# A change to a kernel

A Trainium2 kernel in raw Bass. Each change is traced through the code before it is run; then its result is given, and at the end why.

## The inputs

From the reference program:

~~~python
D_MODEL = 2048
BATCH = 1
SEQ = 512
DEPTH = 1
CTX_LEN = 256
GRID_W = 64
ROPE_BASE = 10000.0
EPS = 1e-6
NEG = -1e30
BLOCK = 128
MLA_HEADS = 8
MLA_NOPE = 128
MLA_ROPE = 64
MLA_V = 128
MLA_Q_RANK = 512
MLA_KV_RANK = 512
MLA_WIDTH = MLA_HEADS * MLA_V
SWA_HEADS = 16
SWA_KV_HEADS = 4
SWA_GROUP = SWA_HEADS // SWA_KV_HEADS
SWA_HEAD_DIM = 64
SWA_WIDTH = SWA_HEADS * SWA_HEAD_DIM
SWA_KV_WIDTH = SWA_KV_HEADS * SWA_HEAD_DIM
WINDOW = 128
IN_SPLITS = (MLA_Q_RANK, MLA_KV_RANK, MLA_ROPE, MLA_WIDTH,
             SWA_WIDTH, SWA_KV_WIDTH, SWA_KV_WIDTH, SWA_WIDTH,
             D_MODEL, D_MODEL)
IN_WIDTH = 512 + 512 + 64 + 1024 + 1024 + 256 + 256 + 1024 + 2 * D_MODEL
kernel_name = "hybrid_mla_swa_sink_gated_dit_block"
_drawn_inputs = setup_inputs
def setup_inputs(seed: int = 0) -> dict:
    key = jax.random.key(seed)
    ks = jax.random.split(key, 20)
    D = D_MODEL
    def nrm(k, shape, fan_in):
        return jax.random.normal(k, shape, jnp.float32) * (fan_in ** -0.5)
    return {
        "x": jax.random.normal(ks[0], (BATCH, SEQ, D), jnp.float32),
        "c": jax.random.normal(ks[1], (BATCH, D), jnp.float32),
        "ctx": jax.random.normal(ks[2], (BATCH, CTX_LEN, D), jnp.float32),
        "c_ctx": jax.random.normal(ks[3], (D,), jnp.float32),
        "w_ada": nrm(ks[4], (DEPTH, D, 3 * D), D),
        "b_ada": 0.02 * jax.random.normal(ks[5], (DEPTH, 3 * D), jnp.float32),
        "norm_g": 1.0 + 0.02 * jax.random.normal(ks[6], (DEPTH, D), jnp.float32),
        "w_in": nrm(ks[7], (DEPTH, D, IN_WIDTH), D),
        "b_in": 0.02 * jax.random.normal(ks[8], (DEPTH, IN_WIDTH), jnp.float32),
        "q_norm_g": 1.0 + 0.02 * jax.random.normal(ks[9], (DEPTH, MLA_Q_RANK), jnp.float32),
        "kv_norm_g": 1.0 + 0.02 * jax.random.normal(ks[10], (DEPTH, MLA_KV_RANK), jnp.float32),
        "w_uq": nrm(ks[11], (DEPTH, MLA_Q_RANK, MLA_HEADS * (MLA_NOPE + MLA_ROPE)), MLA_Q_RANK),
        "w_ukv": nrm(ks[12], (DEPTH, MLA_KV_RANK, MLA_HEADS * (MLA_NOPE + MLA_V)), MLA_KV_RANK),
        "sink": jax.random.normal(ks[13], (DEPTH, SWA_HEADS), jnp.float32),
        "w_branch_a": nrm(ks[14], (DEPTH, MLA_WIDTH, D), MLA_WIDTH),
        "w_branch_b": nrm(ks[15], (DEPTH, SWA_WIDTH, D), SWA_WIDTH),
        "w_out": nrm(ks[16], (DEPTH, D, D), D),
        "final_g": 1.0 + 0.02 * jax.random.normal(ks[17], (D,), jnp.float32),
    }
def setup_inputs(seed=0):
    import zlib
    import numpy as np
    out = dict(_drawn_inputs(seed))
    spreads = {}
    factors = {'b_ada': 5.177,
     'norm_g': 8.0,
     'b_in': 7.587,
     'q_norm_g': 8.0,
     'kv_norm_g': 8.0,
     'sink': 8.0,
     'final_g': 2.826}
    for name, (base, spread) in spreads.items():
        noise = np.random.default_rng([zlib.crc32(name.encode()), seed]).standard_normal(out[name].shape)
        drawn = base * np.exp(spread * noise) if base else spread * noise
        out[name] = __import__('jax').numpy.asarray(drawn.astype(out[name].dtype))
    for name, factor in factors.items():
        out[name] = (out[name] * factor).astype(out[name].dtype)
    return out
~~~

## The kernel

This version passes the check below. Parts that the changes do not touch are left out, as marked.

~~~python
import concourse.bass as bass
from concourse import mybir
from contextlib import ExitStack
F32 = mybir.dt.float32
F32R = mybir.dt.float32r
ALU = mybir.AluOpType
ACT = mybir.ActivationFunctionType
AX = mybir.AxisListType
P = 128
D = 2048
SEQ, CTX = 512, 256
TOK = SEQ + CTX
# ... lines 13 to 17 left out
MLA_HEADS, NOPE, ROPE = 8, 128, 64
MLA_SCALE = float(NOPE + ROPE) ** -0.5
SWA_HEADS, KV_GROUPS, HD = 16, 4, 64
# ... lines 21 to 31 left out
U_Q = U_REST + 2 * 5
U_SWA = U_Q + 4
U_MLA = U_SWA + KV_GROUPS * 8 - 4
U_MG = U_MLA + MLA_HEADS * 4
# ... lines 36 to 57 left out
def build(nc, xT_d, x_d, cT_d, gate_w_d, pair_d, b_adaT_d, b_gate_d, norm_gT_d, stream_d, biasT_d, qn_gT_d, kvn_gT_d,
          sink_d, final_g_d, cos_d, sin_d, rot_d, ident_d, masks_d, out_d):
    es = ExitStack()
    with es:
        base = (nc.sbuf_base + 63) // 64 * 64
        KB = 1024
        def at(name, off_kb, shape, dt=F32):
            return nc.alloc_sbuf_tensor_at(name, shape, dt, offset=base + int(off_kb * KB))
        def sem(name):
            return es.enter_context(nc.semaphore(name))
# ... lines 68 to 82 left out
        D0 = 105
# ... lines 84 to 114 left out
        masks_f = at("masks_f", D0 + 13, [P, 2, P])
        ckv = at("ckv", D0 + 0, [P, RT, TOK])
        cq = at("cq", D0 + 12, [P, RT, SEQ])
        kpe_hi = at("kpe_hi", D0 + 20, [P, TOK], F32R)
        kpe_lo = at("kpe_lo", D0 + 23, [P, TOK], F32R)
        ks_f = at("ks_f", D0 + 26, [P, 2, TOK])
        vT_f = at("vT_f", D0 + 32, [P, 2, TOK])
        kraw = at("kraw", D0 + 38, [P, 2, TOK])
        krot = at("krot", D0 + 44, [P, SEQ])
        nsq_kv = at("nsq_kv", D0 + 46, [P, RT, TOK])
        nsq_q = at("nsq_q", D0 + 58, [P, RT, SEQ])
        nrstd = at("nrstd", D0 + 46, [P, 2, TOK])
        q_st = at("q_st", D0 + 38, [P, GROUP, SEQ], F32R)
        k_hi2 = at("k_hi2", D0 + 46, [P, TOK], F32R)
        k_lo2 = at("k_lo2", D0 + 49, [P, TOK], F32R)
        v_st = at("v_st", D0 + 52, [P, QB + CB, P], F32R)
        spt_hi = at("spt_hi", D0 + 55, [P, 5, GROUP, P], F32R)
        spt_lo = at("spt_lo", D0 + 65, [P, 5, GROUP, P], F32R)
        sprob = at("sprob", D0 + 75, [P, 2, 5 * P + 1])
        q_hiT = at("q_hiT", D0 + 100.25, [P, SEQ], F32R)
        s_gate = at("s_gate", D0 + 82.25, [P, 2, SEQ])
# ... lines 136 to 141 stand in the diff
        qn_hi = at("qn_hi", D0 + 0, [P, SEQ], F32R)
        qn_lo = at("qn_lo", D0 + 2, [P, SEQ], F32R)
        qr_st = at("qr_st", D0 + 4, [P, SEQ], F32R)
        kn_hi = at("kn_hi", D0 + 6, [P, TOK], F32R)
        kn_lo = at("kn_lo", D0 + 9, [P, TOK], F32R)
        v_hi = at("v_hi", D0 + 12, [P, QB + CB, P], F32R)
        v_lo = at("v_lo", D0 + 15, [P, QB + CB, P], F32R)
        qrf = at("qrf", D0 + 18, [64, SEQ])
        ckv_hi = at("ckv_hi", D0 + 26, [P, RT, TOK], F32R)
        ckv_lo = at("ckv_lo", D0 + 38, [P, RT, TOK], F32R)
        cq_hi = at("cq_hi", D0 + 50, [P, RT, SEQ], F32R)
        cq_lo = at("cq_lo", D0 + 58, [P, RT, SEQ], F32R)
        pt_hi = at("pt_hi", D0 + 66, [P, QB + CB, SEQ], F32R)
        pt_lo = at("pt_lo", D0 + 78, [P, QB + CB, SEQ], F32R)
        prob = at("prob", D0 + 96, [P, 2, TOK])
        a_gate = at("a_gate", D0 + 90, [P, SEQ])
        a_stage = at("a_stage", D0 + 92, [P, 2, SEQ], F32R)
        A = at("A", D0 + 0, [P, 2, 8, SEQ], F32R)
        B = at("B", D0 + 32, [P, 2, 8, SEQ], F32R)
        m_f = at("m_f", D0 + 64, [P, KT, SEQ])
        sg_a = at("sg_a", D0 + 96, [P, SEQ])
# ... lines 163 to 174 left out
        spill_b = nc.dram_tensor("spill_b", [8, P, 2, SEQ], F32, kind="Internal").ap()
        spill_gate = nc.dram_tensor("spill_gate", [4, 2, 512], F32, kind="Internal").ap()
        ps = es.enter_context(nc.psum_tensor("ps", [P, 8, 512], F32))
        def two_banks(b):
            return ps[:, b:b + 2, :].rearrange("p b n -> p (b n)")
        def sems(names):
            return [sem(n) for n in names.split()]
        raw_full = [sem(f"raw_full{s}") for s in range(RAWS)]
        w_hi_done, w_lo_done, w_used = sems("w_hi_done w_lo_done w_used")
        const_in, x_in, late_in, y_in, a_in, b_in = sems("const_in x_in late_in y_in a_in b_in")
        c_in, gate_w_in, gate_spilled, gate_rows_in = sems("c_in gate_w_in gate_spilled gate_rows_in")
        const_made, const_r, nbias_made, silu_exp, silu_step, silu_hi, silu_ready = sems(
            "const_made const_r nbias_made silu_exp silu_step silu_hi silu_ready")
        ada_row_ready, ada_col_ready, ada_col_out, scale_made = sems("ada_row_ready ada_col_ready ada_col_out scale_made")
        sq_made, sq_added, x_root, x_rstd, x_normed = sems("sq_made sq_added x_root x_rstd x_normed")
        h_made, h_hi_done, h_ready = sems("h_made h_hi_done h_ready")
        z_bank_free, z_rest_out, k_rot_ready, k_step, k_roped = sems("z_bank_free z_rest_out k_rot_ready k_step k_roped")
        kpe_hi_done, kpe_lo_done, v_T_ready, v_T_out = sems("kpe_hi_done kpe_lo_done v_T_ready v_T_out")
        n_sq, n_sum, n_root, n_rstd, n_scaled, n_hi, n_lo = sems("rank_squared rank_summed rank_root rank_rstd rank_scaled rank_hi rank_lo")
        swa_q_out, swa_q_rotated, swa_q_step, swa_q_mixed, swa_q_hi, swa_q_lo = sems("swa_q_out swa_q_rotated swa_q_step swa_q_mixed swa_q_hi swa_q_lo")
        swa_k_hi, swa_k_lo, swa_v_hi, swa_v_lo = sems("swa_k_hi swa_k_lo swa_v_hi swa_v_lo")
        swa_s, swa_max, swa_negmax, swa_exp, swa_inv, swa_prob = sems("swa_scores swa_max swa_negmax swa_exp swa_inv swa_prob")
        swa_pT, swa_pT_hi, swa_pT_lo, swa_out, swa_out_low, swa_out_free = sems("swa_probT swa_probT_hi swa_probT_lo swa_out swa_out_low swa_out_free")
        swa_gate_z, swa_gate_exp, swa_gate_step, swa_gated, swa_gated_hi, swa_gated_lo, swa_spilled = sems(
            "swa_gate_z swa_gate_exp swa_gate_step swa_gated swa_gated_hi swa_gated_lo swa_spilled")
        mla_v_proj, mla_qr_proj = sem("mla_v_proj"), sem("mla_qr_proj")
        mla_qk_hi, mla_qk_lo, mla_qr_out, mla_q_rotated, mla_q_step, mla_q_mixed, mla_qr_hi, mla_qr_lo = sems(
            "mla_qk_hi mla_qk_lo mla_qr_out mla_q_rotated mla_q_step mla_q_mixed mla_qr_hi mla_qr_lo")
        mla_v_out, mla_v_T, mla_v_hi, mla_v_lo = sems("mla_v_out mla_v_T mla_v_hi mla_v_lo")
        mla_s, mla_max, mla_negmax, mla_exp, mla_inv, mla_prob = sems("mla_scores mla_max mla_negmax mla_exp mla_inv mla_prob")
        mla_pT, mla_pT_hi, mla_pT_lo, mla_out = sems("mla_probT mla_probT_hi mla_probT_lo mla_out")
        mla_gate_z, mla_gate_exp, mla_gate_step, mla_free, mla_gated_hi, mla_gated_lo, mla_spilled = sems(
            "mla_gate_z mla_gate_exp mla_gate_step mla_free mla_gated_hi mla_gated_lo mla_spilled")
        mg_exp, mg_step, mg_mixed, mg_free = sems("merge_exp merge_step merge_mixed merge_free")
        g_hi_done, g_lo_done, g_used = sems("gate_w_hi_done gate_w_lo_done gate_w_used")
        m_hi_done, m_ready, gate_row_ready, gate_bc_sum, gate_ready = sems("m_hi_done m_ready gate_row_ready gate_bc_sum gate_ready")
        o_free, o_added, o_squared, o_ms, o_root, o_inv, o_final, stored = sems("out_free out_added out_squared out_ms out_root out_inv out_final stored")
        def vT_of(g):
            return vT_f[:, g // 2, :].rearrange("p (k n) -> p k n", n=P)[:, :, 64 * (g % 2):64 * (g % 2) + 64]
        def key_blocks(b):
            return list(range(max(b - 1, 0), min(b + 1, QB - 1) + 1)) + list(range(QB, QB + CB))
        def w_parts(u):
            w = w_slot(u)[0]
            return (w_hi_third[:, :], w_lo_third[:, :]) if w == 2 else (w_hi[:, w, :], w_lo[:, w, :])
        def z_out(t):
            ctx = {0: ps[:, 4, 0:CTX], 2: ps[:, 7, 0:CTX]}.get(t % 4)
            return ps[:, (3, 5, 6, 0, 3, 5, 6, 1)[t], :], ctx
        block = es.enter_context(nc.Block())
        @block.sync
        def _(sp):
            sp.dma_start(cT, cT_d).then_inc(c_in, 16)
            for u in range(RAWS):
                sp.dma_start(raw[:, u, :], stream_d[u]).then_inc(raw_full[u], 16)
            consts = [(pair, pair_d), (b_ada, b_adaT_d), (norm_g, norm_gT_d), (bias, biasT_d), (qn_g, qn_gT_d),
                      (kvn_g, kvn_gT_d), (sink, sink_d), (ident[:, :], ident_d), (rot[:, :], rot_d),
                      (masks_f[:, :, :], masks_d), (cos[:, :], cos_d), (sin[:, :], sin_d)]
            for dst, src in consts:
                sp.dma_start(dst, src).then_inc(const_in, 16)
            def load(u, s):
                sp.wait_ge(w_lo_done, u - (RAWS - 1))
                sp.dma_start(raw[:, s, :], (stream_d[u] if isinstance(u, int) else stream_d[bass.ds(u, 1)].rearrange("u p n -> (u p) n"))).then_inc(raw_full[s], 16)
            def spill(dst, stage, hi_done, lo_done, n, spilled):
                sp.wait_ge(hi_done, n)
                sp.wait_ge(lo_done, n)
                sp.dma_start(dst.rearrange("t p v n -> (t p) v n"), stage.bitcast(F32)).then_inc(spilled, 16)
            for u in range(RAWS, 12):
                load(u, u % RAWS)
                if u % 2 == 0:
                    k = 2 * (u - RAWS)
                    sp.dma_start(xT[:, k:k + 4, :], xT_d[:, k:k + 4, :]).then_inc(x_in, 16)
            n_loop = (U_SWA + AHEAD) // RAWS
            with sp.Fori(3, n_loop) as r:
                for s in range(RAWS):
                    load(r * RAWS + s, s)
            for u in range(n_loop * RAWS, U_SWA + AHEAD):
                load(u, u % RAWS)
            for g in range(KV_GROUPS):
# ... lines 252 to 258 stand in the diff
            with sp.Fori(0, MLA_HEADS - 1) as h:
                head_loads(h, range(4))
                spill(spill_a[bass.ds(h, 1)], a_stage[:, :, :], mla_gated_hi, mla_gated_lo, h + 1, mla_spilled)
            head_loads(MLA_HEADS - 1, range(3))
            sp.wait_ge(swa_spilled, 9 * 16)
            sp.wait_ge(w_used, U_MG - 2)
            for v in range(2):
                sp.dma_start(B[:, v, :, :].bitcast(F32), spill_b[:, :, v, :].rearrange("t p n -> p t n")).then_inc(b_in, 16)
            head_loads(MLA_HEADS - 1, [3])
            spill(spill_a[MLA_HEADS - 1:MLA_HEADS], a_stage[:, :, :], mla_gated_hi, mla_gated_lo, MLA_HEADS, mla_spilled)
            sp.wait_ge(mla_spilled, 8 * 16)
            sp.wait_ge(mla_out, MLA_HEADS)
            def merge_loads(r):
                for j in range(4):
                    for i in range(6):
                        if i < 4:
                            n = r * 16 + (4 * j + i)
                            sp.wait_ge(g_lo_done, n + 1)
                            sp.dma_start(g_w[:, :], gate_w_d[n] if isinstance(n, int) else
                                         gate_w_d[bass.ds(n, 1)].rearrange("u p n -> (u p) n")).then_inc(gate_w_in, 16)
                        c = AHEAD + 6 * j + i
                        load(U_MG + c + r * 24, (U_MG + c) % RAWS)
                        if isinstance(r, int) and j == 0 and i < 4:
                            if i == 3:
                                sp.wait_ge(mla_spilled, 9 * 16)
                            for t in (2 * i, 2 * i + 1):
                                sp.dma_start(A[:, :, t, :].bitcast(F32), spill_a[t]).then_inc(a_in, 16)
                sp.wait_ge(gate_row_ready, r + 2)
                sp.dma_start(spill_gate[r] if isinstance(r, int) else spill_gate[bass.ds(r, 1)].rearrange("c v n -> (c v) n"),
                             gate_row[:, :]).then_inc(gate_spilled, 16)
            merge_loads(0)
            with sp.Fori(1, 4) as r:
                merge_loads(r)
            sp.wait_ge(w_used, U_OUT - 1)
            sp.wait_ge(gate_spilled, 5 * 16)
            sp.dma_start(gate_rows[:, :].rearrange("v (c n) -> v c n", n=512), spill_gate.rearrange("c v n -> v c n")).then_inc(gate_rows_in, 16)
            sp.dma_start(gate_bc[:, :], b_gate_d).then_inc(late_in, 16)
            sp.dma_start(fin_g[:, :], final_g_d).then_inc(late_in, 16)
            sp.wait_ge(w_used, U_OUT)
            sp.dma_start(y[:, :, :], x_d.rearrange("(t p) d -> p t d", p=P)).then_inc(y_in, 16)
            with sp.Fori(0, (U_END - U_OUT - AHEAD) // RAWS) as r:
# ... lines 300 to 303 left out
            for t in range(QB):
                sp.wait_ge(o_final, t + 1)
                sp.dma_start(out_d[t * P:(t + 1) * P, :], y[:, t, :]).then_inc(stored, 16)
            sp.wait_ge(stored, QB * 16)
        @block.gpsimd
        def _(g):
            def split_lo(u, s, w):
                g.wait_ge(w_hi_done, u + 1)
                g.tensor_tensor(w_lo[:, w, :], raw[:, s, :], w_hi[:, w, :].bitcast(F32), ALU.subtract).then_inc(w_lo_done, 1)
# ... lines 313 to 329 left out
        def _(pe):
            mm = nc.tensor.matmul
            PASS = ((w_hi, 0), (w_hi, 1), (w_lo, 0))
            def ada_unit(u, a, bank):
                pe.wait_ge(w_lo_done, u + 1)
                for half in range(2):
                    for lo, wt in enumerate(w_parts(u)):
# ... lines 337 to 346 left out
            def proj(w, kts, lat, ctx, k0=0, parts=None):
                for k in kts:
                    kk = k - k0
                    for n, (wt, lo) in enumerate(PASS):
# ... lines 351 to 467 left out
            def swa_filler(g, s):
                shares = 2 if g < KV_GROUPS - 1 else 4
                f, part = s // shares, s % shares
                u = U_SWA + 8 * g + f
# ... lines 472 to 479 left out
                ks = range((f % 2) * 8 + part * (8 // shares), (f % 2) * 8 + (part + 1) * (8 // shares))
                ins = proj(u % WS, ks, ps[:, 7, :], None, (f % 2) * 8)
                if part == shares - 1:
# ... lines 483 to 491 left out
            def swa_values(g, b):
# ... lines 493 to 495 left out
                for half, pt in enumerate((spt_hi, spt_lo)):
                    pe.wait_ge((swa_pT_hi, swa_pT_lo)[half], g * 16 + 4 * b + 4)
                    for k, kb in enumerate(blocks):
# ... lines 499 to 522 left out
            def mla_proj(u, w, passes):
                for out, c0, mhi, mlo in passes:
                    for k in range(RT):
                        for n, (wt, lo) in enumerate(PASS):
# ... lines 527 to 529 left out
            def mla_scores(h, s):
# ... lines 531 to 535 left out
                for c0, c1 in ((0, SEQ), (SEQ, TOK)):
                    for n, (qq, kk) in enumerate(parts):
# ... lines 538 to 550 left out
            with pe.Fori(0, MLA_HEADS) as h:
# ... lines 552 to 564 left out
                def values(half):
                    cols = slice(half * 256, half * 256 + 256)
                    for p, (vv, pt) in enumerate(((v_hi, pt_hi), (v_lo, pt_hi), (v_hi, pt_lo))):
# ... lines 568 to 574 left out
                kv_proj(P, 2).then_inc(mla_v_proj, 1)
                kv_proj(0, 0).then_inc(w_used, 1)
                pe.wait_ge(mla_v_out, h + 1)
                for k in range(QB + CB):
                    ins = nc.tensor.transpose(two_banks(4)[:, k * P:k * P + P], prob[:, 0, k * P:k * P + P], ident[:, :])
                ins.then_inc(mla_v_T, 1)
                pe.wait_ge(mla_free, h + 1)
                pe.wait_ge(swa_out_free, 17)
                pe.wait_ge(n_lo, 2 * RT)
                pe.wait_ge(w_lo_done, h * 4 + (u0 + 2))
                q_proj(P, 6).then_inc(mla_qr_proj, 1)
                pe.wait_ge(mla_v_lo, h + 1)
                q_proj(0, 4).then_inc(w_used, 1)
                pe.wait_ge(mla_qr_out, h + 1)
                mm(ps[:, 5, :], rot[0:64, :], qrf[:, :], start=True, stop=True).then_inc(mla_q_rotated, 1)
                filler(0, 4)
                pe.wait_ge(mla_qk_lo, h * 2 + 2)
                pe.wait_ge(mla_qr_lo, h + 1)
                mla_scores(h, 0)
                for s in range(QB - 1):
                    mla_scores(h, s + 1)
                    filler(*((4, 8), (8, 12), (12, 14))[s])
                    mla_transpose(h, s)
                values(0)
# ... lines 599 to 605 stand in the diff
                    u0 = U_MG + 6 * j
                    b0 = 4 * (j % 2)
                    def gate_tile(i):
                        k = 4 * j + i
                        pe.wait_ge(g_lo_done, r * 16 + (k + 2))
                        mm(ps[0:2, 6, :], silu_r[:, k, 0:2], g_hi[:, :], start=k == 0, stop=False)
                        mm(ps[0:2, 6, :], silu_r[:, k, 0:2], g_lo[:, :], start=False, stop=k == KT - 1).then_inc(g_used, 1)
                    pe.wait_ge(mg_free, r * 4 + (j + 1))
# ... lines 614 to 619 stand in the diff
                        pe.wait_ge((b_in, a_in)[i], (32, 8 * 16)[i])
                        pe.wait_ge(w_lo_done, r * 24 + (u0 + 4 + i + 1))
                        for k in range(8):
                            for n, (wt, lo) in enumerate(PASS):
                                ins = mm(ps[:, 3 - i, :], wt[:, i, k * P:k * P + P], x[:, lo, k, :],
                                         start=k == 0 and n == 0, stop=k == 7 and n == 2)
                        ins.then_inc(w_used, 1)
            pe.wait_ge(mg_free, KT + 2)
            pe.wait_ge(gate_rows_in, 16)
            for c in range(4):
                mm(ps[:, 4 + c, :], ones[0:2, :], gate_rows[:, c * 512:c * 512 + 512], start=True, stop=True).then_inc(gate_bc_sum, 1)
            with pe.Fori(0, 2) as r:
                for par in range(2):
                    if par:
                        pe.wait_ge(gate_ready, 4)
                    for c in range(8):
                        pe.wait_ge(w_lo_done, U_OUT + par * 8 + c + 1 + r * 16)
                        for half in range(2):
                            k = 2 * c + half
                            if par == 0:
                                pe.wait_ge(m_ready, k + 1)
# ... lines 641 to 651 left out
        def _(act):
            def split_hi(c, off=0, per=0):
                if per == 0:
                    act.wait_ge(raw_full[c % RAWS], (c // RAWS + 1) * 16)
                    if w_slot(c)[1] > 0:
                        act.wait_ge(w_used, w_slot(c)[1])
                    act.copy(w_parts(c)[0], raw[:, c % RAWS, :]).then_inc(w_hi_done, 1)
                else:
                    act.wait_ge(raw_full[c % RAWS], (off * (per // RAWS) + (c // RAWS + 1)) * 16)
                    act.wait_ge(w_used, off * per + (c - 1))
                    act.copy(w_hi[:, c % WS, :], raw[:, c % RAWS, :]).then_inc(w_hi_done, 1)
# ... lines 663 to 666 left out
            split_hi(0)
# ... lines 668 to 680 left out
            for u in range(1, U_S + 1):
                split_hi(u)
# ... lines 683 to 702 left out
            split_hi(U_S + 1)
# ... lines 704 to 715 left out
            for t in range(EARLY):
                split_hi(U_S + t + 2)
                z_tile_out(t, U_S + t + 1)
            for t in range(EARLY, 8):
                u = U_Z + 2 * (t - EARLY)
                split_hi(u + 2)
                z_tile_out(t, u + 2)
                split_hi(u + 3)
# ... lines 724 to 727 left out
            for t in range(5):
                u = U_REST + 2 * t
                split_hi(u + 2)
# ... lines 731 to 737 left out
                split_hi(u + 3)
# ... lines 739 to 747 left out
            split_hi(U_Q + 2)
# ... lines 749 to 752 left out
            split_hi(U_Q + 3)
            split_hi(U_Q + 4)
            act.wait_ge(w_used, U_Q + 4)
            biased(qf2[:, 1, :], ps[:, 4, :], bias[:, B_SWA + 1:B_SWA + 2]).then_inc(swa_q_out, 1)
            split_hi(U_Q + 5)
# ... lines 758 to 789 left out
            def swa_gated_hi_of(g, j):
                act.wait_ge(swa_gated, 2 * g + j + 1)
                act.wait_ge(swa_spilled, (2 * g + j + 1) * 16)
                act.copy(s_stage[:, 0, :], b_T[:, j, :]).then_inc(swa_gated_hi, 1)
            for part in (0, 1):
                swa_keys(0, part)
            for j in range(2):
                swa_queries(0, 0, j)
            swa_softmax(0, 0)
            swa_keys(0, 2)
            for j in range(2):
                swa_queries(0, 1, j)
            swa_values_hi(0)
            for g in range(KV_GROUPS):
                last = g == KV_GROUPS - 1
                shares = 4 if last else 2
                for s in range(16):
                    b, n = s // GROUP, s % GROUP
                    nb = len(key_blocks(b))
                    if s < 15:
                        swa_softmax(g, s + 1)
# ... lines 811 to 817 stand in the diff
                            if j == 0:
# ... lines 819 to 824 stand in the diff
                            swa_values_hi(g)
                    act.wait_ge(swa_pT, g * 16 + s + 1)
                    act.copy(spt_hi[:, 0:nb, n, :], two_banks(4)[:, 0:nb * P].rearrange("p (k n) -> p k n", n=P)).then_inc(swa_pT_hi, 1)
                    if s == 15 and not last:
                        swa_softmax(g + 1, 0)
                        swa_keys(g + 1, 2)
                        for j in range(2):
                            swa_queries(g + 1, 1, j)
                    if s in (13, 14) and not last:
                        if s == 13:
                            swa_keys(g + 1, 0)
# ... lines 836 to 842 stand in the diff
                        act.wait_ge(swa_k_lo, 3 * KV_GROUPS)
                        act.copy(ckv_hi[:, s - 4, :], ckv[:, s - 4, :]).then_inc(n_hi, 1)
                    if s == (7 if last else 11):
                        swa_gate_exp_of(g, 0)
                    if s == 15:
                        swa_gate_exp_of(g, 1)
# ... lines 849 to 856 stand in the diff
                if s >= 2:
                    act.wait_ge(mla_pT, h * QB + (s - 1))
                act.activation(prob[:, s % 2, :], two_banks(2 * (s % 2))[:, 0:TOK], ACT.Exp,
                               bias=neg_max[:, s % 2:s % 2 + 1], scale=MLA_SCALE,
                               accum_out=row_sum[:, s % 2:s % 2 + 1]).then_inc(mla_exp, 1)
            with act.Fori(0, MLA_HEADS) as h:
                u0 = U_MLA
                act.wait_ge(mla_v_proj, h + 1)
                act.copy(prob[:, 0, :], two_banks(2)[:, 0:TOK]).then_inc(mla_v_out, 1)
                act.wait_ge(w_used, h * 4 + (u0 + 1))
                act.copy(kn_hi[:, :], two_banks(0)[:, 0:TOK]).then_inc(mla_qk_hi, 1)
                act.wait_ge(mla_v_T, h + 1)
                act.copy(v_hi[:, :, :], two_banks(4)[:, 0:TOK].rearrange("p (k n) -> p k n", n=P)).then_inc(mla_v_hi, 1)
                split_hi(u0 + 2, h, 4)
                act.wait_ge(mla_qr_proj, h + 1)
                act.copy(qrf[:, :], ps[0:64, 6, :]).then_inc(mla_qr_out, 1)
                act.wait_ge(w_used, h * 4 + (u0 + 2))
                act.copy(qn_hi[:, :], ps[:, 4, :]).then_inc(mla_qk_hi, 1)
                act.wait_ge(mla_q_mixed, h + 1)
                act.copy(qr_st[0:64, :], qrf[:, :]).then_inc(mla_qr_hi, 1)
                split_hi(u0 + 3, h, 4)
                mla_softmax(h, 0)
                for s in range(QB):
                    if s < QB - 1:
# ... lines 881 to 886 stand in the diff
                act.wait_ge(mla_gate_z, h + 1)
                act.activation(prob[:, 1, 0:SEQ], a_gate[:, :], ACT.Exp, scale=-1.0).then_inc(mla_gate_exp, 1)
# ... lines 889 to 895 stand in the diff
                    u0 = U_MG + 6 * j
                    def gate_hi(i):
                        k = 4 * j + i
                        act.wait_ge(gate_w_in, (r * 16 + (k + 1)) * 16)
                        act.wait_ge(g_used, r * 16 + k) if k else act.wait_ge(gate_row_ready, r + 1)
                        act.copy(g_hi[:, :], g_w[:, :]).then_inc(g_hi_done, 1)
                    gate_hi(0)
                    split_hi(u0 + 2, r, 24)
                    gate_hi(1)
                    for i, sg in enumerate((sg_a, sg_b)):
# ... lines 906 to 911 stand in the diff
                                       bias=nbias[:, bass.ds(r * 8 + (B_MG + 2 * j + i), 1)]).then_inc(mg_exp, 1)
                        if i == 0:
                            split_hi(u0 + 3, r, 24)
                            gate_hi(2)
                            split_hi(u0 + 4, r, 24)
                            gate_hi(3)
                    if j == 3:
                        act.wait_ge(g_used, r * 16 + 16)
                        act.wait_ge(gate_spilled, (r + 1) * 16)
                        act.copy(gate_row[:, :], ps[0:2, 6, :]).then_inc(gate_row_ready, 1)
                    split_hi(u0 + 6, r, 24)
                    split_hi(u0 + 7, r, 24)
            act.wait_ge(w_used, U_OUT)
            for k in range(KT):
                act.wait_ge(mg_free, k + 3)
                act.copy(m_hi[:, k, :], m_f[:, k, :]).then_inc(m_hi_done, 1)
            def out_chunk(r, par, last):
                for c in range(8):
                    if not (last and c >= 6):
                        split_hi(U_OUT + par * 8 + c + 2, r, 16)
                for t in range(QB):
# ... lines 933 to 946 left out
        def _(dve):
            tt, ts, stt = dve.tensor_tensor, dve.tensor_scalar, dve.scalar_tensor_tensor
            def f(ap):
                return ap.bitcast(F32)
# ... lines 951 to 954 left out
            dve.memset(row_inv, 0.0).then_inc(mla_free, 1)
            dve.memset(tok_ms, 0.0).then_inc(mg_free, 2)
            dve.memset(tok_inv, 0.0).then_inc(o_free, 2 * QB)
            dve.memset(sumsq, 0.0).then_inc(swa_spilled, 16)
            dve.memset(shift, 0.0).then_inc(mla_spilled, 16)
# ... lines 960 to 970 left out
            tt(silu_parts[:, :, :, 1], silu_c, f(silu_parts[:, :, :, 0]), ALU.subtract).then_inc(silu_ready, 1)
            def split_lo(u):
                dve.wait_ge(w_hi_done, u + 1)
                tt(w_parts(u)[1], raw[:, u % RAWS, :], f(w_parts(u)[0]), ALU.subtract).then_inc(w_lo_done, 1)
# ... lines 975 to 982 left out
            def h_lo_of(k):
                dve.wait_ge(h_hi_done, k + 1)
                tt(h_lo[:, k, :], xT[:, k, 0:SEQ], f(h_hi[:, k, :]), ALU.subtract)
                tt(hc_lo[:, k, :], xT[:, k, SEQ:TOK], f(hc_hi[:, k, :]), ALU.subtract).then_inc(h_ready, 1)
# ... lines 987 to 1010 left out
            for t in range(3):
# ... lines 1012 to 1020 left out
                if t == 0:
                    dve.wait_ge(kpe_hi_done, 1)
                    dve.wait_ge(k_roped, 1)
                    tt(kpe_lo[0:64, :], kraw[0:64, 0, :], f(kpe_hi[0:64, :]), ALU.subtract)
                    tt(kpe_lo[64:P, :], kraw[0:64, 0, :], f(kpe_hi[0:64, :]), ALU.subtract).then_inc(kpe_lo_done, 1)
# ... lines 1026 to 1061 left out
            def swa_keys_lo(g, part):
                rows, c = slice(64 * (g % 2), 64 * (g % 2) + 64), K_PARTS[part]
                dve.wait_ge(swa_k_hi, 3 * g + part + 1)
                tt(k_lo2[0:64, c], ks_f[rows, g // 2, c], f(k_hi2[rows, c]), ALU.subtract)
                tt(k_lo2[64:P, c], ks_f[rows, g // 2, c], f(k_hi2[rows, c]), ALU.subtract).then_inc(swa_k_lo, 1)
            def swa_queries_lo(g, part, j):
# ... lines 1068 to 1070 left out
                tt(q_st[64:P, 2 * j, c], qf2[0:64, j, c], f(q_st[0:64, 2 * j, c]), ALU.subtract)
                tt(q_st[64:P, 2 * j + 1, c], qf2[64:P, j, c], f(q_hiT[64:P, c]), ALU.subtract).then_inc(swa_q_lo, 1)
            def swa_block_out(blk):
                g, b = blk // QB, blk % QB
                dve.wait_ge(swa_out_low, blk + 1)
                if g and b == 0:
                    dve.wait_ge(swa_gated_lo, 2 * g)
                for odd in range(2):
                    ins = tt(b_T[64 * odd:64 * odd + 64, :, b * P:b * P + P],
# ... lines 1080 to 1082 left out
            def swa_values_lo(g):
                dve.wait_ge(swa_v_hi, g + 1)
                tt(v_st[:, :, 64:P], vT_of(g), f(v_st[:, :, 0:64]), ALU.subtract).then_inc(swa_v_lo, 1)
# ... lines 1086 to 1097 left out
            def swa_gated_of(g, j):
# ... lines 1099 to 1101 left out
                tt(b_T[:, j, :], b_T[:, j, :], s_gate[:, j, :], ALU.mult).then_inc(swa_gated, 1)
            def swa_gated_lo_of(g, j):
                dve.wait_ge(swa_gated_hi, 2 * g + j + 1)
                tt(s_stage[:, 1, :], b_T[:, j, :], f(s_stage[:, 0, :]), ALU.subtract).then_inc(swa_gated_lo, 1)
# ... lines 1106 to 1116 left out
            for g in range(KV_GROUPS):
                last = g == KV_GROUPS - 1
                for s in range(16):
# ... lines 1120 to 1125 left out
                    if s in ((7, 15) if last else (11, 15)):
                        j = int(s == 15)
                        c = B_SWA + 4 * g + 2 + j
                        u = U_SWA + 8 * g + (0 if last else 4) + 2 * j + 2
                        dve.wait_ge(w_used, u)
                        ts(s_gate[:, j, :], ps[:, 7, :], bias[:, c:c + 1], None, ALU.add).then_inc(swa_gate_z, 1)
                    if n == 0 and g * 4 + b >= 1:
                        swa_block_out(g * 4 + b - 1)
                        if s == 0:
                            swa_values_lo(g)
                    dve.wait_ge(swa_pT_hi, g * 16 + s + 1)
                    tt(spt_lo[:, 0:nb, n, :], two_banks(4)[:, 0:nb * P].rearrange("p (k n) -> p k n", n=P),
                       f(spt_hi[:, 0:nb, n, :]), ALU.subtract).then_inc(swa_pT_lo, 1)
                    if s == 15 and not last:
                        swa_unit(g + 1, 0)
                        swa_keys_lo(g + 1, 2)
                        for j in range(2):
                            swa_queries_lo(g + 1, 1, j)
                    if s in ROTATE and not last:
                        swa_rope(2 * g + 2 + ROTATE.index(s))
                    if g and s == 0:
                        swa_gate_of(g - 1, 1, (1, 2))
                        swa_gated_of(g - 1, 0)
                    if g and s == 1:
# ... lines 1150 to 1156 stand in the diff
                        swa_gate_of(g, 0, (p,))
                    if s == 15 and not last:
                        swa_gate_of(g, 1, (0,))
                    if s in (13, 14) and not last:
                        if s == 13:
                            swa_keys_lo(g + 1, 0)
                        swa_queries_lo(g + 1, 0, s - 13)
            for k in range(RT):
                dve.wait_ge(n_hi, k + 1)
                tt(ckv_lo[:, k, :], ckv[:, k, :], f(ckv_hi[:, k, :]), ALU.subtract).then_inc(n_lo, 1)
            swa_block_out(KV_GROUPS * QB - 1)
            for k in range(RT):
# ... lines 1169 to 1179 stand in the diff
                normalise(n, s % 2, prob[:, s % 2, :], mla_exp, mla_inv, mla_prob)
            with dve.Fori(0, MLA_HEADS) as h:
                u0 = U_MLA
                rope_cos, rope_sin = prob[0:64, 1, 0:SEQ], a_gate[0:64, :]
                dve.wait_ge(mla_qk_hi, h * 2 + 1)
                tt(kn_lo[:, :], two_banks(0)[:, 0:TOK], f(kn_hi[:, :]), ALU.subtract).then_inc(mla_qk_lo, 1)
                dve.wait_ge(mla_v_hi, h + 1)
# ... lines 1187 to 1192 stand in the diff
                tt(qrf[:, :], rope_cos, rope_sin, ALU.add).then_inc(mla_q_mixed, 1)
                dve.wait_ge(mla_qk_hi, h * 2 + 2)
                tt(qn_lo[:, :], ps[:, 4, :], f(qn_hi[:, :]), ALU.subtract).then_inc(mla_qk_lo, 1)
                dve.wait_ge(mla_qr_hi, h + 1)
                tt(qr_st[64:P, :], qrf[:, :], f(qr_st[0:64, :]), ALU.subtract).then_inc(mla_qr_lo, 1)
                mla_unit(h, 0)
                for s in range(QB):
                    if s < QB - 1:
                        mla_unit(h, s + 1)
                    dve.wait_ge(mla_pT_hi, h * QB + (s + 1))
                    tt(pt_lo[:, :, s * P:s * P + P], two_banks(4)[:, 0:TOK].rearrange("p (k n) -> p k n", n=P),
                       f(pt_hi[:, :, s * P:s * P + P]), ALU.subtract).then_inc(mla_pT_lo, 1)
                dve.wait_ge(w_used, h * 4 + (u0 + 4))
                ts(a_gate[:, :], ps[:, 7, :], bias[:, bass.ds(h + B_MLA, 1)], None, ALU.add).then_inc(mla_gate_z, 1)
                e = prob[:, 1, 0:SEQ]
                dve.wait_ge(mla_gate_exp, h + 1)
                sigmoid_of(e, h * 3, mla_gate_step)
                tt(a_gate[:, :], a_gate[:, :], e, ALU.mult).then_inc(mla_gate_step, 1)
                dve.wait_ge(mla_gate_step, h * 3 + 3)
                dve.wait_ge(mla_out, h + 1)
                tt(a_gate[:, :], ps[:, 6, :], a_gate[:, :], ALU.mult).then_inc(mla_free, 1)
                dve.wait_ge(mla_gated_hi, h + 1)
                tt(a_stage[:, 1, :], a_gate[:, :], f(a_stage[:, 0, :]), ALU.subtract).then_inc(mla_gated_lo, 1)
                dve.wait_ge(mla_gated_lo, h + 1)
            with dve.Fori(0, 4) as r:
                for j in range(4):
                    def gate_lo(i):
                        k = 4 * j + i
                        dve.wait_ge(g_hi_done, r * 16 + (k + 1))
                        tt(g_lo[:, :], g_w[:, :], f(g_hi[:, :]), ALU.subtract).then_inc(g_lo_done, 1)
                    gate_lo(0)
                    gate_lo(1)
                    for i, sg in enumerate((sg_a, sg_b)):
                        if i == 1:
                            gate_lo(2)
                            gate_lo(3)
                        dve.wait_ge(mg_exp, r * 8 + (2 * j + i + 1))
                        sigmoid_of(sg[:, :], (r * 8 + (2 * j + i)) * 2, mg_step)
                    for i, sg in ((1, sg_b), (0, sg_a)):
                        dve.wait_ge(mg_step, r * 16 + (4 * j + 2 * i + 2))
# ... lines 1233 to 1238 stand in the diff
                tt(m_lo[:, k, :], m_f[:, k, :], f(m_hi[:, k, :]), ALU.subtract).then_inc(m_ready, 1)
            for k in range(4):
                m_lo_of(k)
            dve.wait_ge(late_in, 32)
            for c in range(4):
                dve.wait_ge(gate_bc_sum, c + 1)
                gc = gate_bc[:, c * 512:c * 512 + 512]
                tt(gc, gc, ps[:, 4 + c, :], ALU.add).then_inc(gate_ready, 1)
            for k in range(4, KT):
                m_lo_of(k)
            dve.wait_ge(y_in, 16)
            dve.wait_ge(gate_ready, 4)
            with dve.Fori(0, 2) as r:
                for par in range(2):
                    cc = bass.ds(r * 1024 + par * 512, 512)
                    dve.wait_ge(w_used, r * 16 + (U_OUT + par * 8 + 8))
                    for t in range(QB):
                        n = (r * 2 + par) * QB + (t + 1)
                        tt(y_add[:, t, :], ps[:, 4 * par + t, :], gate_bc[:, cc], ALU.mult).then_inc(o_free, 1)
                        dve.wait_ge(o_free, n + 2 * QB)
                        tt(y[:, t, cc], y[:, t, cc], y_add[:, t, :], ALU.add).then_inc(o_added, 1)
# ... lines 1260 to 1283 left out
    return np.cos(ang).astype(np.float32), np.sin(ang).astype(np.float32), rot, np.eye(P, dtype=np.float32), masks
def kernel(**inputs):
# ... lines 1286 to 1303 left out
    mla_cols = [gate_a + P * h for h in range(MLA_HEADS)]
# ... lines 1305 to 1324 left out
    for h in range(MLA_HEADS):
# ... lines 1326 to 1373 left out
~~~

## The check

Each version is built for the chip and then run in the instruction-level simulator with its race detector on. The run must end, and the outputs must be finite and agree with the reference within bounds. A version can fail by a data race, a semaphore race, a deadlock, NaN or inf, wrong values, a read of memory that it has not written, or a refusal by the build. The simulator fills memory that was never written with NaN and refuses most reads of bytes that still belong to an earlier tile.

## Change 1, to the kernel above

~~~diff
--- before.py
+++ after.py
@@ -136,6 +136,7 @@
         b_T = at("b_T", D0 + 86.25, [P, 2, SEQ])
         s_stage = at("s_stage", D0 + 90.25, [P, 2, SEQ], F32R)
         qf2 = at("qf2", D0 + 94.25, [P, 2, SEQ])
+        s_stage_last = at("s_stage_last", D0 + 75, [P, 2, SEQ], F32R)
         gate_e = at("gate_e", D0 + 80.25, [P, SEQ])
         qt = at("qt", D0 + 98.25, [P, SEQ])
         o_low = at("o_low", D0 + 100.25, [64, SEQ])
@@ -252,7 +253,7 @@
                 for u in range(U_SWA + 8 * g + AHEAD, min(U_SWA + 8 * g + 8, U_MLA) + AHEAD):
                     load(u, u % RAWS)
                 for j in range(2):
-                    spill(spill_b[2 * g + j:2 * g + j + 1], s_stage[:, :, :], swa_gated_hi, swa_gated_lo, 2 * g + j + 1, swa_spilled)
+                    spill(spill_b[2 * g + j:2 * g + j + 1], s_stage_last[:, :, :] if 2 * g + j == 7 else s_stage[:, :, :], swa_gated_hi, swa_gated_lo, 2 * g + j + 1, swa_spilled)
             def head_loads(h, cs):
                 for c in cs:
                     load(U_MLA + AHEAD + c + h * 4, (U_MLA + AHEAD + c) % RAWS)
@@ -599,7 +600,6 @@
                 mla_transpose(h, QB - 1)
                 filler(14, 16)
                 values(1).then_inc(mla_out, 1)
-            pe.wait_ge(mla_free, MLA_HEADS + 1)
             with pe.Fori(0, 4) as r:
                 pe.wait_ge(gate_row_ready, r + 1)
                 for j in range(4):
@@ -614,6 +614,8 @@
                     for i in range(4):
                         pe.wait_ge(w_lo_done, r * 24 + (u0 + i + 1))
                         proj(i % 2, range(i % 2 * 8, i % 2 * 8 + 8), ps[:, b0 + i // 2, :], None, i % 2 * 8).then_inc(w_used, 1)
+                        if i == 0:
+                            pe.wait_ge(mla_free, MLA_HEADS + 1)
                         gate_tile(i)
                     pe.wait_ge(mg_free, r * 4 + (j + 2))
                     for i, x in enumerate((B, A)):
@@ -811,7 +813,6 @@
                     elif not last:
                         swa_keys(g + 1, 1)
                     if s % shares == shares - 1:
-                        split_hi(U_SWA + 8 * g + s // shares + 2)
                         if s in (3, 7) and not last:
                             j = s // 4
                             act.wait_ge(w_used, U_SWA + 8 * g + 2 * j + 2)
@@ -819,6 +820,7 @@
                                 act.wait_ge(swa_q_lo, 4 * g + 4)
                             c = B_SWA + 4 * (g + 1) + j
                             biased(qf2[:, j, :], ps[:, 7, :], bias[:, c:c + 1]).then_inc(swa_q_out, 1)
+                        split_hi(U_SWA + 8 * g + s // shares + 2)
                     if n == 0 and g * 4 + b >= 1:
                         swa_out_low_of(g * 4 + b - 1)
                         if s == 0:
@@ -836,7 +838,7 @@
                         swa_queries(g + 1, 0, s - 13)
                     if s == 1 and g:
                         swa_gated_hi_of(g - 1, 0)
-                    if s == 2 and g:
+                    if s == 3 and g:
                         swa_gated_hi_of(g - 1, 1)
                     if last and 4 <= s < 4 + RT:
                         act.wait_ge(swa_v_lo, KV_GROUPS)
@@ -849,8 +851,6 @@
             swa_out_low_of(KV_GROUPS * QB - 1)
             for k in range(RT):
                 act.copy(cq_hi[:, k, :], cq[:, k, :]).then_inc(n_hi, 1)
-            swa_gated_hi_of(3, 0)
-            swa_gated_hi_of(3, 1)
             act.wait_ge(n_lo, 2 * RT)
             def mla_softmax(h, s):
                 act.wait_ge(mla_negmax, h * QB + (s + 1))
@@ -881,6 +881,8 @@
                         mla_softmax(h, s + 1)
                     if s == 0:
                         split_hi(u0 + 4, h, 4)
+                    if s == 0:
+                        act.wait_ge(swa_spilled, 9 * 16)
                     act.wait_ge(mla_pT, h * QB + (s + 1))
                     act.copy(pt_hi[:, :, s * P:s * P + P], two_banks(4)[:, 0:TOK].rearrange("p (k n) -> p k n", n=P)).then_inc(mla_pT_hi, 1)
                 split_hi(u0 + 5, h, 4)
@@ -889,7 +891,6 @@
                 act.wait_ge(mla_free, h + 2)
                 act.wait_ge(mla_spilled, (h + 1) * 16)
                 act.copy(a_stage[:, 0, :], a_gate[:, :]).then_inc(mla_gated_hi, 1)
-            act.wait_ge(mla_spilled, 9 * 16)
             act.wait_ge(nbias_made, 1)
             with act.Fori(0, 4) as r:
                 for j in range(4):
@@ -906,6 +907,7 @@
                         act.wait_ge(w_used, r * 24 + (u0 + 2 * i + 2))
                         if i == 0:
                             act.wait_ge(mg_free, r * 4 + (j + 2))
+                            act.wait_ge(mla_free, MLA_HEADS + 1)
                         else:
                             split_hi(u0 + 5, r, 24)
                         act.activation(sg[:, :], ps[:, 4 * (j % 2) + i, :], ACT.Exp, scale=-1.0,
@@ -1150,7 +1152,7 @@
                         swa_gate_of(g - 1, 1, (3,))
                         swa_gated_of(g - 1, 1)
                         swa_gated_lo_of(g - 1, 0)
-                    if g and s == 2:
+                    if g and s == 3:
                         swa_gated_lo_of(g - 1, 1)
                     p = s - (8 if last else 12)
                     if 0 <= p < 4:
@@ -1169,11 +1171,14 @@
                 dve.wait_ge(n_hi, RT + k + 1)
                 tt(cq_lo[:, k, :], cq[:, k, :], f(cq_hi[:, k, :]), ALU.subtract).then_inc(n_lo, 1)
             swa_gate_of(3, 1)
-            for j in range(2):
+            for j, stage in enumerate((s_stage, s_stage_last)):
                 swa_gated_of(3, j)
-            for j in range(2):
-                swa_gated_lo_of(3, j)
-            dve.wait_ge(swa_spilled, 9 * 16)
+                dve.wait_ge(swa_gated, 7 + j)
+                if j == 0:
+                    dve.wait_ge(swa_spilled, 7 * 16)
+                dve.tensor_copy(stage[:, 0, :], b_T[:, j, :]).then_inc(swa_gated_hi, 1)
+                dve.wait_ge(swa_gated_hi, 7 + j)
+                tt(stage[:, 1, :], b_T[:, j, :], f(stage[:, 0, :]), ALU.subtract).then_inc(swa_gated_lo, 1)
             def mla_unit(h, s):
                 n = h * QB + (s + 1)
                 row_max(n, s % 2, two_banks(2 * (s % 2))[:, 0:TOK], mla_s, mla_max, mla_negmax, MLA_SCALE)
@@ -1187,6 +1192,7 @@
                 tt(v_lo[:, :, :], two_banks(4)[:, 0:TOK].rearrange("p (k n) -> p k n", n=P), f(v_hi[:, :, :]), ALU.subtract).then_inc(mla_v_lo, 1)
                 dve.wait_ge(mla_qr_out, h + 1)
                 tt(rope_cos, qrf[:, :], cos[0:64, :], ALU.mult)
+                dve.wait_ge(swa_spilled, 8 * 16)
                 dve.wait_ge(mla_q_rotated, h + 1)
                 tt(rope_sin, ps[0:64, 5, :], sin[0:64, :], ALU.mult).then_inc(mla_q_step, 1)
                 dve.wait_ge(mla_q_step, h + 1)
@@ -1233,6 +1239,7 @@
                         dve.wait_ge(w_used, r * 24 + (U_MG + 6 * j + 6 - i))
                         tt(sg[:, :], sg[:, :], ps[:, 2 + i, :], ALU.mult).then_inc(mg_mixed, 1)
                     dve.wait_ge(mg_mixed, r * 8 + (2 * j + 2))
+                    dve.wait_ge(mla_spilled, 9 * 16)
                     tt(m_f[:, bass.ds(r * 4 + j, 1), :].rearrange("p a n -> p (a n)"), sg_a[:, :], sg_b[:, :], ALU.add).then_inc(mg_free, 1)
             def m_lo_of(k):
                 dve.wait_ge(m_hi_done, k + 1)
~~~

### Trace

**1. The hunks in order.**
- New name `s_stage_last`, at D0+75, 4 KiB, F32R.
- SP: spill 8 (`2 * g + j == 7`) takes `s_stage_last`.
- PE: `mla_free` wait moves from before the merge loop to after its first `proj`.
- ACT: in the SWA loop, `split_hi` moves after the `biased` copy into `qf2`.
- ACT and DVE: second gated half moves from s == 2 to s == 3.
- ACT: both `swa_gated_hi_of(3, ...)` go. `swa_spilled >= 9*16` is added before the first `pt_hi` write.
- ACT: `mla_spilled >= 9*16` before the merge goes. `mla_free` is added before the `sg_a` write.
- DVE: the tail of SWA makes hi and lo itself for j = 0, 1, and its `swa_spilled >= 9*16` goes.
- DVE: `swa_spilled >= 8*16` before `rope_sin`. `mla_spilled >= 9*16` before `m_f`.

**2. Bytes of `s_stage_last`.** It covers D0+75 to 79. `sprob` is 2 × 641 × 4 = 5128 bytes, D0+75 to just past 80. `spt_lo` ends at 75, and `gate_e` starts at 80.25. Could a `sprob` reader be alive at the new write? DVE has passed `dve.wait_ge(swa_pT_hi, g * 16 + s + 1)` at 64, ACT gave that after `swa_pT` 64, and the PE transposes from `sprob` come before it. That user is finished.

Next users are `pt_hi` (66 to 78) and `pt_lo` (78 to 90). ACT waits for `swa_spilled` 9*16 before the first `pt_hi` copy. That is the full total: 16 from the DVE memset plus eight spills. `pt_lo` follows `mla_pT_hi`, hence the same wait.

**3. New DVE block, counts.** `swa_gated` gets two per group, so 7 and 8 are right. `swa_gated_hi` now has ACT for 1..6 and DVE for 7, 8. Can 7 overtake 6? DVE first waits `swa_spilled` 7*16, the memset plus spills 1..6, and spill 6 needed `swa_gated_hi` 6. Spill 7 cannot contribute, since it needs the copy that follows the wait. The copy into `s_stage` is therefore safe, and the two incrementers are ordered. `tensor_copy` and `tt` on SBUF operands are ordinary Vector work, and the self-wait on `swa_gated_hi` orders the read of the hi half.

**4. ACT without `swa_gated_hi_of(3, j)`.** In head 0 ACT writes `prob[:, 0, :]` (96 to 99) and `kn_hi` (6 to 9). `o_low` (100.25 on) is read by the last `swa_block_out`, which DVE issues before the `cq_lo` subtractions, and ACT still waits `n_lo` 2*RT. No write by ACT lands on `s_stage` until `a_stage` (92 to 96), after its 9*16 wait. Closed.

**5. s == 2 to s == 3.** Group g ≥ 1: DVE gates half 1 at s = 1, lo half 0 at s = 1, lo half 1 now at s = 3. The next writer of `b_T` is `swa_block_out(4g)` at s = 4, with `dve.wait_ge(swa_gated_lo, 2 * g)`; the needed increment comes one trip earlier on the same queue. Does ACT stall before it reaches the later hi copy? At s = 3 it first does `split_hi(U_SWA + 8g + 3)`, while SP holds loads from U_SWA+8g+AHEAD on behind spill 2g. This closes if AHEAD is at least 4; its value is left out. The ring is RAWS = 4 (xT loads u = 4, 6, 8, 10 give k = 0, 4, 8, 12; the loop starts at 3 for u = 12), and an AHEAD of 4 makes 32 − AHEAD divide evenly in the out loop. That supports 4 without proving it; no fault is claimed here.

**6. `split_hi` after `biased`.** s = 3, j = 0: `biased` waits `w_used` U_SWA+8g+2. The moved split has c = U_SWA+8g+3, and its slot wait, at a ring of two, is also c−1 = U_SWA+8g+2. At s = 7 both are +4. `swa_q_lo` 4g+4 was produced during the previous group. No cycle.

**7. Merge start on PE.** The only PE write ahead of the moved wait is bank 0 (j = 0, i = 0). Bank 0's last readers are exp and row max of head 7, s = 2, and the PE transpose of that head follows them. Bank 6, read by `tt(a_gate, ps[:, 6, :], ...)`, is written in `gate_tile` after `mla_free` 9. Banks 2 to 5 come later still. DVE's ninth `mla_free` needs `mla_out` and `mla_gate_exp`, neither of which needs the merge, so nothing cycles.

**8. Merge start on ACT and DVE.** `sg_a` at 96 sits on `prob[:, 0, :]`; `mla_free` 9 puts it after PE's transposes of head 7, since DVE gives it only after `mla_out`. `a_stage` lies inside `m_f` (64 to 96), written by DVE after `mla_spilled` 9*16, the full total. `g_hi`'s address is left out, but `m_f` is live in the merge, so `g_hi` cannot sensibly lie on `a_stage`.

**9. `dve.wait_ge(swa_spilled, 8 * 16)` before `rope_sin`.** `rope_sin` is `a_gate[0:64, :]`, D0+90 to 92. `s_stage` is 90.25 to 94.25, and spill 7 reads it. The wait is meant to say "spill 7 is done". Total after spill 8 is 144; the wait asks 128.

Can spill 8 be in flight at the same time? Formerly each hi copy n waited for `swa_spilled` n*16, so only one spill was outstanding. Now DVE at j = 1 has no spill wait (`if j == 0:` guards it). It gives `swa_gated_hi` 8 and `swa_gated_lo` 8 directly after j = 0's work. SP issues spill 7 on 7/7 and spill 8 on 8/8, with no completion wait between. DVE meets the 8*16 wait only later, in head 0.

**10. What meets 128.** Start value 112. Spill 7 adds 16 and spill 8 adds 16, both on `swa_spilled`. The Trainium skill's DMA page says completion is not FIFO per issuing engine, and that when two DMAs in flight share one semaphore a wait for the earlier one's count can pass through the later one's increments. So 128 may be a mixture of both spills' increments, while spill 7 still reads `s_stage`. Then `tt(rope_sin, ...)` overwrites bytes 90.25 to 92 under it. Other waits between the lo copy and that write (`mla_qk_hi`, `mla_qr_out`, `mla_q_rotated`, `mla_v_hi`) come from ACT and PE, which do not wait on spill 7 before this point; ACT's 9*16 wait comes later, at s == 0 of the softmax loop.

**11. Other waits on this semaphore.** ACT's 9*16 and SP's 9*16 ask for the whole sum and are unambiguous. DVE's 7*16 is covered in step 3. Only 8*16 is an intermediate value with two transfers outstanding.

**12. Weighing.** Bytes, banks and cycles close on the printed lines, with AHEAD and `g_hi`'s address among the unseen values. The fault is the 8*16 wait, which different increments can satisfy; the data overlap on `s_stage` is its consequence. In likely timing spill 7 lands long before, so values would come out right, and only the detector would object. The forecast is a semaphore race on `swa_spilled`, with some chance that the checker treats same-queue DMAs as ordered.

Verdict before the run: it fails with a semaphore race (chance of passing: 24 in 100).

### Result

The version failed with a semaphore race.

~~~text
SemaphoreRace: DVE (I-9059) waits for semaphore $180 swa_spilled >= 128, which can be met by SP (I-300) (incremented it to 128) and also by SP (I-303) (incremented it to 144): on hardware the wait may pass after either.
~~~

## Trying a fix

Steps 9 and 10 found it. DVE (I-9059) is the `8 * 16` wait before `rope_sin`. SP (I-300), reaching 128, and SP (I-303), reaching 144, fit spills 7 and 8, both in flight after the memset and six spills made 112. The wait has to count both transfers.

~~~diff
--- before.py
+++ after.py
@@ -1193,5 +1193,5 @@
                 dve.wait_ge(mla_qr_out, h + 1)
                 tt(rope_cos, qrf[:, :], cos[0:64, :], ALU.mult)
-                dve.wait_ge(swa_spilled, 8 * 16)
+                dve.wait_ge(swa_spilled, 9 * 16)
                 dve.wait_ge(mla_q_rotated, h + 1)
                 tt(rope_sin, ps[0:64, 5, :], sin[0:64, :], ALU.mult).then_inc(mla_q_step, 1)
~~~

144 is the full total, memset plus eight spills, so neither spill can be missing when `rope_sin` is written. No cycle appears: SP issues both spills after the same loads, and DVE makes both halves before head 0. The two stages and the overlapping spills stay, as does the moved merge start. The remaining risk is a second fault hidden in the MLA or merge part, where `g_hi` and `sg_b` have unprinted addresses. Chance of passing: 85 in 100.

The patched version passed the check.

The run confirms that a wait for all 144 leaves no ambiguous count. It is a cure on the printed lines, though the patched version was not run on a chip. It adds more order than needed: `rope_sin` needs only spill 7, and DVE now also waits for spill 8 in `s_stage_last`, so spill 8 can no longer run under `rope_sin` and the DVE work after it, though the two spills may still overlap each other. ACT's later `9 * 16` adds no order, since ACT has by then passed its wait for `mla_q_mixed`, which DVE gives after the new wait. The merge hunks were not tested alone.

## Why change 1 failed

The message shows the rule: where a wait can be met by one increment and also by another, as here, the one that it did not count is safe only if it is ordered after the wait or after the increments that the wait counted. Spill 8's increment is ordered after neither. The Trainium skill's DMA page gives the mechanism: two DMAs in flight on one semaphore can fill each other's count. Before the change, ACT's `(2 * g + j + 1) * 16` ahead of each hi copy kept one spill outstanding, and DVE's `9 * 16` stood before the heads. A chip could be harmed (not run): `rope_sin`, at D0+90 to 92, would overwrite `s_stage` from 90.25 while spill 7 reads it.

The trace in hindsight. The forecast before the first run was right. Steps 9 and 10 decided it, and step 11 recounts correctly that the `9*16` waits ask for the whole sum.

Step 5 is false for the last group: "At s = 3 it first does `split_hi(U_SWA + 8g + 3)`". With `shares = 4` at g = 3 the unit is U_SWA+8g+2; +3 holds for g = 1 and 2. Nothing depends on it.

Step 5 also leaned on AHEAD, and step 8 guessed at the address of `g_hi`; both are left out. The patched version keeps those edits, so the check did not object to them. Step 12's doubt about same-queue DMAs is settled: the checker does not take these two completions as ordered.

To carry over. When a change removes the wait that kept one DMA outstanding per semaphore, recount every wait below the semaphore's total and check that each increment it does not count is ordered after the wait or after the increments it does count; waiting for the whole total, or giving the later DMA a separate semaphore, makes the count unambiguous.
